# A change to a kernel

A Trainium2 kernel in raw Bass. Each change is traced through the code before it is run; then its result is given, and at the end why.

## The inputs

From the reference program:

~~~python
D_MODEL = 1024
BATCH = 1
SEQ = 512
DEPTH = 1
SB_HEADS = 8
SB_HEAD_DIM = 64
SB_WIDTH = SB_HEADS * SB_HEAD_DIM
SB_BLOCK = 128
GDN_HEADS = 4
GDN_HEAD_DIM = 128
GDN_WIDTH = GDN_HEADS * GDN_HEAD_DIM
GDN_CONV = 4
GDN_CHUNK = 64
D_MIX = SB_WIDTH + GDN_WIDTH
D_IN = 3 * SB_WIDTH + 4 * GDN_WIDTH + 2 * GDN_HEADS
PEER_HEADS = 8
PEER_NKEYS = 128
PEER_EXPERTS = PEER_NKEYS * PEER_NKEYS
PEER_DKEY = 256
PEER_HALF = PEER_DKEY // 2
PEER_TOPK = 16
PEER_TOKEN_BLOCK = 128
EPS = 1e-6
kernel_name = 'hybrid_stickbreak_gdn_peer'
_drawn_inputs = setup_inputs
def setup_inputs(seed: int = 0) -> dict:
    key = jax.random.key(seed)
    ks = jax.random.split(key, 17)
    f32 = jnp.float32
    L = DEPTH
    def nrm(k, shape, scale):
        return jax.random.normal(k, shape, f32) * scale
    def gain(k, shape):
        return 1.0 + 0.02 * jax.random.normal(k, shape, f32)
    dt = jnp.exp(jax.random.uniform(ks[8], (L, GDN_HEADS), f32, math.log(1e-3), math.log(1e-1)))
    return {
        'x': jax.random.normal(ks[0], (BATCH, SEQ, D_MODEL), f32),
        'norm1_g': gain(ks[1], (L, D_MODEL)),
        'w_in': nrm(ks[2], (L, D_MODEL, D_IN), D_MODEL ** -0.5),
        'sb_q_norm_g': gain(ks[3], (L, SB_HEAD_DIM)),
        'sb_k_norm_g': gain(ks[4], (L, SB_HEAD_DIM)),
        'sb_out_norm_g': gain(ks[5], (L, SB_HEAD_DIM)),
        'gdn_conv_w': nrm(ks[6], (L, GDN_CONV, 3 * GDN_WIDTH), GDN_CONV ** -0.5),
        'gdn_a_log': jnp.log(jax.random.uniform(ks[7], (L, GDN_HEADS), f32, 1.0, 16.0)),
        'gdn_dt_bias': dt + jnp.log(-jnp.expm1(-dt)),
        'gdn_out_norm_g': gain(ks[9], (L, GDN_HEAD_DIM)),
        'w_out': nrm(ks[10], (L, D_MIX, D_MODEL), D_MIX ** -0.5),
        'norm2_g': gain(ks[11], (L, D_MODEL)),
        'peer_w_q': nrm(ks[12], (L, D_MODEL, PEER_HEADS * PEER_DKEY), D_MODEL ** -0.5),
        'peer_keys1': nrm(ks[13], (L, PEER_HEADS, PEER_NKEYS, PEER_HALF), PEER_HALF ** -0.5),
        'peer_keys2': nrm(ks[14], (L, PEER_HEADS, PEER_NKEYS, PEER_HALF), PEER_HALF ** -0.5),
        'peer_u': nrm(ks[15], (L, PEER_EXPERTS, D_MODEL), D_MODEL ** -0.5),
        'peer_v': nrm(ks[16], (L, PEER_EXPERTS, D_MODEL), PEER_TOPK ** -0.5),
    }
def setup_inputs(seed=0):
    import zlib
    import numpy as np
    out = dict(_drawn_inputs(seed))
    spreads = {}
    factors = {'sb_q_norm_g': 5.552,
     'sb_k_norm_g': 6.448,
     'sb_out_norm_g': 3.399,
     'gdn_out_norm_g': 15.256,
     'norm2_g': 13.034}
    for name, (base, spread) in spreads.items():
        noise = np.random.default_rng([zlib.crc32(name.encode()), seed]).standard_normal(out[name].shape)
        drawn = base * np.exp(spread * noise) if base else spread * noise
        out[name] = __import__('jax').numpy.asarray(drawn.astype(out[name].dtype))
    for name, factor in factors.items():
        out[name] = (out[name] * factor).astype(out[name].dtype)
    return out
~~~

## The kernel

This version passes the check below. Parts that the changes do not touch are left out, as marked.

~~~python
import math
from contextlib import ExitStack
import concourse.bass as bass
from concourse import mybir
ALU = mybir.AluOpType
ACT = mybir.ActivationFunctionType
AX = mybir.AxisListType
F32 = mybir.dt.float32
I32 = mybir.dt.int32
U32 = mybir.dt.uint32
P = 128
D = 1024
T = 512
NT = T // P
DC = D // P
SBH, SBD = 8, 64
SBW = SBH * SBD
GH, GD = 4, 128
GW = GH * GD
CONV = 4
EPS = 1e-6
COL_GQ, COL_Z = 3 * SBW, 3 * SBW + 3 * GW
COL_AB = COL_Z + GW
PH, NKEYS, HALF, TOPK = 8, 128, 128, 16
KEY_BITS = 7
NS = 2 * PH
SEL = PH * TOPK
# ... lines 28 to 31 left out
GT = 2
NG = NT // GT
TG = GT * P
# ... lines 35 to 41 stand in the diff
WRING = [3, 2]
AT_ONCE = [4, 2, 1, 1]
# ... lines 44 to 46 left out
UH = 2
UK = UH * TOPK
NQ = P // UK
# ... lines 50 to 52 left out
CHOOSE_AT, CHOOSE_EVERY = SEL - 20, 14
LINKS = 13
def link_places():
# ... lines 56 to 67 stand in the diff
SOFT_BEFORE = 8
WEIGH_BEFORE, WEIGH_AFTER = [UK - 4, UK - 3, UK - 2], [1, 2, 3]
SOFT = {UK * (k + 1) - SOFT_BEFORE: k for k in range(UNITS)}
def spread(main, extra):
    out, j = [], 0
    for i, m in enumerate(main):
        out.append(m)
        want = len(extra) * (i + 1) // len(main)
        out += extra[j:want]
        j = want
    return out
# ... lines 79 to 81 left out
def unit_of(g, name, part, k):
    return 4 * BLOCKS[g].index(name) + 2 * part + k
def inverse(t):
    return [("bc", t, 0), ("kk", t, 0)] + [(kind, t, lv) for lv in range(NL) for kind in ("x", "y")]
# ... lines 86 to 91 left out
        for kind, behind in (("z", 0), ("r", ahead), ("o", ahead + 1), ("sp", 1)):
# ... lines 93 to 99 left out
def first_group():
    after = {0: [("ga", 0, 0)], 1: [("silu", 0, 0), ("ga", 0, 1)], 4: [("silu", 0, 3), ("sqr", 0, 0)],
# ... lines 102 to 130 stand in the diff
             11: [("sback", 2, 0), ("sback", 3, 0)]}
    for u in range(12):
        out.append(("proj", 1, u))
# ... lines 134 to 164 left out
    at = {}
# ... lines 166 to 182 left out
def banks_of(step, turn):
    kind, t, i = step
# ... lines 185 to 187 left out
    if kind in ("kk", "x", "mk", "nw", "os") or kind == "mix" and t < GT:
        return [a]
    if kind in ("qk", "y", "mv", "vn", "st"):
        return [b]
# ... lines 192 to 198 stand in the diff
        return [(a, b)[i if kind == "h2T" else "qs".index(kind)]]
    if kind in ("h2T", "q", "s"):
# ... lines 201 to 206 stand in the diff
def layer_kernel(nc, x, norm1_g, w_in, w_ab, sb_q_norm_g, sb_k_norm_g, sb_out_norm_g, gdn_conv_w, gdn_a_log,
                 gdn_dt_bias, gdn_out_norm_g, w_out, norm2_g, peer_w_q, keys_t, peer_u, peer_v, out):
# ... lines 209 to 211 left out
    w_q_d = peer_w_q[0].rearrange("(c p) n -> p c n", p=P)
# ... lines 213 to 225 left out
    with ExitStack() as ctx:
        def sb(name, shape, dt=F32):
# ... lines 228 to 230 left out
        arena = sb("arena", [P, 211 * KB])
        def at(kb, *shape):
            n = math.prod(shape)
            o = int(kb * KB)
            v = arena[:, o:o + n]
            if len(shape) == 2:
                v = v.rearrange("p (a b) -> p a b", a=shape[0])
            elif len(shape) == 3:
                v = v.rearrange("p (a b c) -> p a b c", a=shape[0], b=shape[1])
            return v
        xs = at(0, NT, D)
        S = at(189, GH, P)
        lv_mask = at(191, NL, P)
        sv = [at(194.5, GT, SBW), at(166, GT, SBW)]
# ... lines 245 to 247 left out
        wab = at(187.5, DC, 2 * GH)
        halo = at(187.75, 3 * GH, CONV - 1)
# ... lines 250 to 255 stand in the diff
        diag = [at(126, GT, P), at(178, GT, P)]
        raw = [[at(138, TG + CONV - 1), at(139.03125, TG + CONV - 1)], [at(134, TG + CONV - 1), at(135.03125, TG + CONV - 1)]]
# ... lines 258 to 270 left out
        og = [at(182, GT, GW), at(134, GT, GW)]
# ... lines 272 to 279 left out
        mixT = [at(k, DC, P) for k in (203, 207, 118, 118)]
        h2 = at(102, D)
        w_out_s = [[at(48 + 4 * c, D) for c in range(DC)], [at(k, D) for k in (194.5, 198.5, 178, 110, 114, 162, 166, 170)]]
        w_q_h = [[at(k + 4 * c, NS * HALF // 2) for c in range(DC)] for k in (16, 138)]
        w_q_s = [at(138 + 8 * c, NS * HALF) for c in range(DC)]
        keysT = at(130, NS, NKEYS)
        UB, VB = 8, 10
# ... lines 287 to 295 stand in the diff
        dots, gel, wt = (at(91 + 0.5 * i, SEL) for i in range(3))
        eidT = [at(92.5 + 0.125 * i, UK).bitcast(U32) for i in range(2 * PH // UH)]
        wT = at(93.5, UK)
# ... lines 299 to 307 left out
        g2b = at(106, D)
        qs = [at(110, NS, P), at(122, NS, P)]
        h2T = [at(k, DC, P) for k in (118, 182, 118, 118)]
# ... lines 311 to 320 left out
        cwc = sb("cwc", [P, 3 * GH, CONV])
        abc = sb("abc", [P, 2 * GH])
        st = sb("st", [P, 4, 32])
        quarter = st[:, 3, 32 - NQ:]
        ab = sb("ab", [P, NT, 2 * GH])
        gt = sb("gt", [P, 10, NT, GH])
        g_, beta, ngc, egc, nbe, ekd, etot, gt1, gt2, gt3 = (gt[:, i] for i in range(10))
        psum = ctx.enter_context(nc.psum_tensor("psum", [P, 8, 512], F32))
        bank = [psum[:, i] for i in range(8)]
        h2p = psum[:, 4:6].rearrange("p a b -> p (a b)")
        u_in = [sem(f"u_in{i}") for i in range(UB)]
        v_in = [sem(f"v_in{i}") for i in range(VB)]
        first_in = [sem(f"first_in{i}") for i in range(FIRST)]
        tail_in = [sem(f"tail_in{i}") for i in range(UB)]
        w_block_in = [[sem(f"w{g}{i}_in") for i in range(WRING[g])] for g in range(NG)]
        x_in = [sem(f"x{t}_in") for t in range(NT)]
# ... lines 337 to 344 stand in the diff
            "linked", "weighed", "gel_rdy", "z_clear", "y_half", "y_out", "last_out", "stored")}
        def filled(kind, t, i=0, slot=0):
            b, n = USE[kind, t, i, slot]
            return bank_full[b], n
        def read(kind, t, i=0, slot=0):
            b, n = USE[kind, t, i, slot]
            return bank_read[b], n
        def bank_for(kind, t, i=0, slot=0):
            return bank[USE[kind, t, i, slot][0]]
        def heads(v):
            return v.rearrange("p (h i) -> p h i", h=GH)
# ... lines 356 to 359 left out
        def linked(t, h, link):
            return s["linked"], CHOICES.index((t, h)) * LINKS + link + 1
        def of(g):
            return slice(g * GT, (g + 1) * GT)
# ... lines 364 to 377 stand in the diff
            return group, place, group * (UK // NQ) + place
        pars = [(cwc[:], gdn_conv_w),
                (abc[:, 0:GH], gdn_a_log[0].partition_broadcast(P)),
# ... lines 381 to 387 left out
        def _(sp):
            def w_block(g, b):
                block_ = BLOCK_COL[BLOCKS[g][b // 2]] // WCOLS + b % 2
                slot = b % WRING[g]
                if b >= WRING[g]:
                    sp.wait_ge(*filled("proj", g, 2 * (b - WRING[g]) + 1))
                sp.dma_start(wbuf[g][slot], w_in[block_]).then_inc(w_block_in[g][slot], 16)
            for t in range(GT):
                sp.dma_start(xs[:, t], x_d[:, t]).then_inc(x_in[t], 16)
            w_block(0, 0)
            sp.dma_start(g1c[:], norm1_g).then_inc(s["g1_in"], 16)
            sp.dma_start(wab, w_ab).then_inc(s["wab_in"], 16)
            for dst, src in pars:
                sp.dma_start(dst, src).then_inc(s["par_in"], 16)
            for b in range(1, NBLK):
# ... lines 403 to 408 stand in the diff
            sp.wait_ge(*filled("y", 1, NL - 1))
            for t in range(GT):
# ... lines 411 to 424 stand in the diff
            sp.wait_ge(*filled("ss", 1, 1))
            sp.dma_start(w_out_s[1][2], w_out_d[:, 2]).then_inc(s["wout_in"], 16)
            for t in range(GT, NT):
                sp.wait_ge(*filled("y", t, NL - 1))
                sp.wait_ge(*read("qk", t))
            for c in (3, 4):
                sp.dma_start(w_out_s[1][c], w_out_d[:, c]).then_inc(s["wout_in"], 16)
            sp.wait_ge(*filled("mk", 3))
# ... lines 433 to 443 left out
            sp.dma_start(keysT, keys_t[0].rearrange("a d n -> d a n")).then_inc(s["keys_in"], 16)
            sp.wait_ge(*filled("wo", 3, 1))
            for c in (3, 4, 5, 7):
                sp.dma_start(w_q_s[c], w_q_d[:, c]).then_inc(s["wq_in"], 16)
            for i in range(NT):
                for half in range(2 if i < NT - 1 else 1):
                    cols = slice(half * 512, (half + 1) * 512)
                    sp.wait_ge(s["y_out"], 2 * i + half + 1)
                    for q in range(NQ):
                        sp.dma_start(out_d[q * UK:(q + 1) * UK, i, cols], xs[q::NQ, i, cols]).then_inc(s["stored"], 16)
# ... lines 454 to 459 stand in the diff
                return pool.affine_select(out=dst, in_=src, compare_op=op, fill=fill, base=base,
                                          pattern=[[step, P]], channel_multiplier=cm)
            tri(ident[:], ones[:], ALU.is_equal, 0, 1, -1, 0.0).then_inc(s["ident_rdy"], 1)
# ... lines 463 to 492 left out
            pool.engine_nop().then_inc(s["consts"], 1)
            def gather_u(i, c):
# ... lines 495 to 507 stand in the diff
                    pool.wait_ge(s["wo_part"], n - FIRST + 1)
                elif n == FIRST + UB - 1:
                    pool.wait_ge(*filled("wo", 1, 1))
                if n >= FIRST + UB:
                    pool.wait_ge(s["u_free"], n - UB + 1)
# ... lines 513 to 515 left out
            def gather_v(k, j):
# ... lines 517 to 523 left out
                if TAIL <= n < TAIL + UB:
                    pool.wait_ge(s["u_free"], NT * SEL - UB + n - TAIL + 1)
                pool.indirect_dma_start(row, None, v_d,
                                        bass.IndirectOffsetOnAxis(ap=eidT[k % (2 * PH // UH)][:, at_:at_ + 1], axis=0)
                                        ).then_inc(landed, 16)
# ... lines 529 to 535 stand in the diff
                    pool.wait_ge(*filled("q", 1, 1))
                if EARLY_AT <= n < EARLY_AT + EARLY:
                    gather_v(*divmod(n - EARLY_AT, UK))
# ... lines 539 to 541 left out
        def _(pe):
# ... lines 543 to 547 left out
            def project(g, u):
                name, part, k = unit(g, u)
# ... lines 550 to 623 left out
            def delta(kind, t, i):
                g = t // GT
                tile_ = slice(t % GT * P, (t % GT + 1) * P)
                cols = [slice(h * P, (h + 1) * P) for h in range(GH)]
# ... lines 628 to 715 left out
            def step_(kind, t, i):
# ... lines 717 to 753 left out
                elif kind == "wo" and t == 1:
                    if i == 0:
                        both = [claim("wo", 1, half) for half in range(2)]
                        for a in range(2):
                            pe.wait_ge(*read("mix", 1, a))
                        for c in range(DC):
# ... lines 760 to 764 left out
                            if c < DC - 1:
                                mm.then_inc(s["wo_part"], 1)
                        mm.then_inc(filled("wo", 1, 1)[0], 1)
                elif kind == "wo":
                    ps = claim("wo", t, i)
                    for a in range(2):
                        pe.wait_ge(*read("mix", t, a))
                    if i == 0:
                        pe.wait_ge(s["wout_in"], 16 * DC * (t // GT + 1))
                    for c in range(DC):
                        mm = pe.matmul(ps, mixT[t][:, c], w_out_s[t // GT][c][:, i * 512:(i + 1) * 512], start=c == 0, stop=c == DC - 1)
# ... lines 776 to 782 stand in the diff
                elif kind == "q":
                    ps = claim("q", t, i)
# ... lines 785 to 795 stand in the diff
                    mm.then_inc(filled("q", t, i)[0], 1)
                elif kind == "s":
# ... lines 798 to 804 stand in the diff
                    delta(kind, t, i)
            def load_y(i):
# ... lines 807 to 811 left out
                for half in range(2):
                    pe.wait_ge(*read("wo", i, half))
# ... lines 814 to 850 left out
        def _(act):
# ... lines 852 to 862 left out
                    act.activation(gt2[:, tiles], gt2[:, tiles], ACT.Ln, bias=1.0).then_inc(s["gate_act"], 1)
# ... lines 864 to 872 left out
                    act.activation(lnrs[:, tiles], rs_k[:, tiles], ACT.Ln).then_inc(s["gate_act"], 1)
            def projected(g, u):
                name, part, k = unit(g, u)
# ... lines 876 to 884 left out
                else:
                    dst = sv[g] if name == "sv" else stage[name][g]
                    ins = act.copy(dst[:, k, part * WCOLS:(part + 1) * WCOLS], ps)
                ins.then_inc(read("proj", g, u)[0], 1)
            def silu(g, u):
                name, part, k = unit(g, u)
                n = UNITS_DONE.index(("proj", g, u))
                act.wait_ge(s["conv_done"], n + 1)
                dst = {"gk": gkT, "gq": gqT, "gv": gvT}[name][g][:, 2 * part + k]
                act.activation(dst, conv[g][n % 2], ACT.Silu).then_inc(s["silu_done"], 1)
            def attention(kind, t, i):
                n, g = STICKS.index((t, i)), t // GT
# ... lines 897 to 903 stand in the diff
                        act.wait_ge(s["r_ps"], n - 1)
# ... lines 905 to 910 left out
                    act.activation(e, e, ACT.Ln, bias=1.0).then_inc(s["l_rdy"], 1)
# ... lines 912 to 916 left out
                else:
                    hs, n = step_heads(t, i), AT_ONCE[t]
                    act.wait_ge(*filled("o", t, i))
                    act.copy(osb[g][:, t % GT].rearrange("p (h d) -> p h d", d=SBD)[:, hs[0]:hs[-1] + 1:2],
                             bank_for("o", t, i)[:, 0:n * SBD].rearrange("p (h d) -> p h d", d=SBD)).then_inc(read("o", t, i)[0], 1)
            def step_(kind, t, i):
                g = t // GT
                if kind == "xsq":
                    if t:
# ... lines 926 to 936 stand in the diff
                    act.wait_ge(*filled("ht", t, i))
                    act.activation(hT[t][:, i], bank_for("ht", t, i)[:, 0:TG], ACT.Copy, scale=g1c[:, i:i + 1]).then_inc(read("ht", t, i)[0], 1)
                elif kind == "proj":
# ... lines 940 to 959 left out
                elif kind == "sback":
                    act.wait_ge(*filled("sback", t, i))
                    act.activation((skT if i else sqT)[g][:, :, t % GT * P:(t % GT + 1) * P], heads(bank_for("sback", t, i)), ACT.Copy,
                                   scale=sgc[:, i:i + 1]).then_inc(read("sback", t, i)[0], 1)
# ... lines 964 to 992 left out
                elif kind == "os":
                    act.wait_ge(*filled("os", t))
# ... lines 995 to 997 left out
                    act.copy(og[g][:, t % GT], bank_for("os", t)).then_inc(read("os", t)[0], 1)
                elif kind == "osn":
                    act.drain()
                    act.activation(osb_sq[t], osb[g] if t >= GT else osb[g][:, t], ACT.Square).then_inc(s["osq_rdy"], 1)
                elif kind == "mix":
                    act.wait_ge(*filled("mix", t, i))
                    if t == 3 and i == 0:
                        act.wait_ge(*filled("wo", 2, 1))
                    gain = ggc[:] if i else sgc[:, 2:3]
                    act.activation(mixT[t][:, 4 * i:4 * i + 4], heads(bank_for("mix", t, i)), ACT.Copy, scale=gain
                                   ).then_inc(read("mix", t, i)[0], 1)
                elif kind == "h2T":
                    act.wait_ge(*filled("h2T", t, i))
                    if t == 1 and i == 0:
                        act.wait_ge(s["u_free"], FIRST)
                    elif t and i == 0:
                        act.wait_ge(*filled("q", t - 1, 3))
                    act.copy(h2T[t][:, 4 * i:4 * i + 4], heads(bank_for("h2T", t, i))).then_inc(read("h2T", t, i)[0], 1)
                elif kind == "q":
                    act.wait_ge(*filled("q", t, i))
# ... lines 1018 to 1028 stand in the diff
                v = gates[k * UK // SEL % 2][:, k * UK % SEL:k * UK % SEL + UK]
                act.wait_ge(*linked(k * UH // PH, k * UH % PH + UH - 1, 7))
                act.activation(v, v, ACT.Exp).then_inc(s["e_out"], 1)
            def finish(i):
                for half in range(2):
                    if half:
                        act.wait_ge(s["v_free"], SEL * (i + 1))
                    else:
# ... lines 1037 to 1043 stand in the diff
                    for b in (4, 5):
                        act.wait_ge(bank_read[b], BEFORE_USES[b])
                for half in range(2):
                    ins = act.copy(bank[4 + half], h2[:, half * 512:(half + 1) * 512])
                ins.then_inc(s["h2p_rdy"], 1)
            def gelu(k):
                c = slice(k % (SEL // UK) * UK, (k % (SEL // UK) + 1) * UK)
                act.wait_ge(s["u_free"], (k + 1) * UK)
# ... lines 1052 to 1073 left out
        def _(dve):
            def rsqrt(dst, v, n, add):
                t = st[:, 2, 0:dst.shape[-1]]
                w = st[:, 1, 0:dst.shape[-1]]
                dve.tensor_scalar(w, v, n, add, ALU.mult, ALU.add)
                dve.drain()
                dve.tensor_scalar(dst.bitcast(I32), w.bitcast(I32), 1, None, ALU.arith_shift_right)
                dve.drain()
                dve.tensor_scalar(dst.bitcast(I32), dst.bitcast(I32), -1.0, float(0x5F3759DF), ALU.mult, ALU.add)
                dve.drain()
                for _ in range(3):
                    dve.tensor_tensor(t, dst, dst, ALU.mult)
                    dve.drain()
                    dve.scalar_tensor_tensor(t, t, -0.5, w, ALU.mult, ALU.mult)
# ... lines 1088 to 1101 stand in the diff
                    for i in range(2):
                        dve.wait_ge(*filled("mix", 1, i))
                for k in range(GT):
                    ins = dve.tensor_scalar(diag[g][:, k], ident[:], xsc[:, n + k:n + k + 1], None, ALU.mult)
                ins.then_inc(s["diag_rdy"], 1)
            def conv_unit(g, u):
                name, part, k = unit(g, u)
# ... lines 1109 to 1136 left out
                    dve.scalar_tensor_tensor(gt2[:, tiles], gt1[:, tiles], -1.0, gt1[:, tiles], ALU.mult, ALU.min).then_inc(s["gate_dve"], 1)
# ... lines 1138 to 1159 left out
            def lengths(g, i):
# ... lines 1161 to 1165 left out
                dst = (rq if i else rs_k)[:, of(g)].rearrange("p t h -> p (t h)")
# ... lines 1167 to 1173 left out
            def norm_heads(v, sq, extra):
                if len(v.shape) == 3:
                    v, sq = (a.rearrange("p t (h d) -> p (t h) d", d=SBD) for a in (v, sq))
                else:
                    v, sq = (a.rearrange("p (h d) -> p h d", d=SBD) for a in (v, sq))
                n = v.shape[1]
                ss, rs = st[:, 3, 0:n], st[:, 0, 0:n]
# ... lines 1181 to 1196 left out
            def delta(kind, t, i):
# ... lines 1198 to 1203 left out
                    dve.tensor_tensor(decT[t], heads(bank_for("bc", t)), causal_add[:].unsqueeze(1).to_broadcast([P, GH, P]), ALU.add
                                      ).then_inc(read("bc", t)[0], 1)
                    dve.wait_ge(s["silu_done"], 12 * g + 4)
                    dve.wait_ge(*filled("bc", t, 0, 1))
                    dve.tensor_tensor(kbT[t], gkT[g][:, :, tile_], heads(bank_for("bc", t, 0, 1)), ALU.mult
                                      ).then_inc(read("bc", t, 0, 1)[0], 1)
# ... lines 1210 to 1212 left out
                    dve.tensor_tensor(AT_[t], heads(bank_for("kk", t)), decT[t], ALU.mult).then_inc(read("kk", t)[0], 1)
# ... lines 1214 to 1217 left out
                    dve.tensor_tensor(attnT[t], heads(bank_for("qk", t)), decT[t], ALU.mult).then_inc(read("qk", t)[0], 1)
# ... lines 1219 to 1249 left out
                elif kind == "st":
# ... lines 1251 to 1254 left out
                    dve.tensor_tensor(S, S, heads(bank_for("st", t)), ALU.add).then_inc(read("st", t)[0], 1)
                    dve.drain()
                    dve.engine_nop().then_inc(s["s_rdy"], 1)
                elif kind == "on":
                    both = t < GT
                    n = GH + SBH if both else GH
# ... lines 1261 to 1268 stand in the diff
                    if both:
                        dve.wait_ge(s["osq_rdy"], t + 1)
                        dve.tensor_reduce(st[:, 3, GH:n], osb_sq[t].rearrange("p (h d) -> p h d", h=SBH), AX.X, ALU.add)
# ... lines 1272 to 1274 left out
                    if both:
                        v = osb[g][:, t % GT].rearrange("p (h d) -> p h d", h=SBH)
# ... lines 1277 to 1282 stand in the diff
                        ins = dve.scalar_tensor_tensor(og[g][:, t % GT, c], og[g][:, t % GT, c], rs[:, h:h + 1], ztok[g][:, t % GT, c],
                                                       ALU.mult, ALU.mult)
                    ins.then_inc(s["on_rdy"], 1)
            def norm2(t):
                xt = xs[:, t]
                if t >= 1:
                    dve.wait_ge(s["h2p_rdy"], t)
# ... lines 1290 to 1300 stand in the diff
                    scale_x(t)
                elif kind == "proj" and unit(t, i)[0] in CHANNELS:
# ... lines 1303 to 1307 left out
                elif kind == "sn":
                    dve.wait_ge(s["sq_rdy"], NORMED.index(("sn", t, i)) + 1)
                    v, sq = stage["sk" if i else "sq"][g], squares[g]
                    if g == 0:
                        v, sq = v[:, t], sq[:, t]
                    norm_heads(v, sq, 1.0 if i else SBD ** -0.5).then_inc(s["snorm"], 1)
# ... lines 1314 to 1317 left out
                    norm_heads(osb[g] if t >= GT else osb[g][:, t], osb_sq[t], 1.0).then_inc(s["osn_rdy"], 1)
                elif kind == "add":
# ... lines 1320 to 1338 stand in the diff
                    for a in range(2):
# ... lines 1340 to 1421 left out
                dve.tensor_tensor_reduce(row, row, h2p, 1.0, 0.0, ALU.mult, ALU.add, dots[:, c:c + 1]).then_inc(s["u_free"], 1)
# ... lines 1423 to 1438 left out
def kernel(**inputs):
# ... lines 1440 to 1453 left out
    for name in ("x", "norm1_g", "w_in", "w_ab", "sb_q_norm_g", "sb_k_norm_g", "sb_out_norm_g", "gdn_conv_w", "gdn_a_log",
# ... lines 1455 to 1457 left out
        args.append(nc.dram_tensor(f"in_{name}", v.shape, _mybir.dt.from_np(v.dtype), kind="ExternalInput").ap())
# ... lines 1459 to 1462 left out
~~~

## The check

Each version is built for the chip and then run in the instruction-level simulator with its race detector on. The run must end, and the outputs must be finite and agree with the reference within bounds. A version can fail by a data race, a semaphore race, a deadlock, NaN or inf, wrong values, a read of memory that it has not written, or a refusal by the build. The simulator fills memory that was never written with NaN and refuses most reads of bytes that still belong to an earlier tile.

## Change 1, to the kernel above

~~~diff
--- before.py
+++ after.py
@@ -35,7 +35,7 @@
 BLOCK_COL = {"gq": COL_GQ, "gk": COL_GQ + GW, "gv": COL_GQ + 2 * GW, "z": COL_Z,
              "sq": 0, "sk": SBW, "sv": 2 * SBW}
 CHANNELS = ("gq", "gk", "gv")
-BLOCKS = [["gk", "gq", "gv", "z", "sk", "sq", "sv"], ["sk", "sq", "sv", "gk", "gq", "gv", "z"]]
+BLOCKS = [["gk", "gq", "gv", "sk", "sq", "sv", "z"], ["sk", "sq", "sv", "gk", "gq", "gv", "z"]]
 WCOLS = 256
 NBLK = 2 * len(BLOCKS[0])
 NUNIT = 2 * NBLK
@@ -56,12 +56,12 @@
     at = {}
     first = {(i, h): (i - 1) * SEL + CHOOSE_AT + CHOOSE_EVERY * h for i in range(1, NT) for h in range(PH)}
     first.update({(0, h): 24 + CHOOSE_EVERY * (h - 3) for h in range(3, PH)})
-    first[0, 2] = 9
+    first[0, 2] = 11
     for choice, n in first.items():
         for link in range(LINKS):
             at.setdefault(n + link, []).append(choice + (link,))
     for link in range(LINKS):
-        at.setdefault(1 + link // 2, []).append((0, 1, link))
+        at.setdefault(2 + link // 2, []).append((0, 1, link))
     return at
 LINK_AT = link_places()
 CHOICES = [(0, 0)] + sorted({choice[:2] for links in LINK_AT.values() for choice in links})
@@ -102,29 +102,31 @@
              5: [("ss", 0, 0), ("silu", 0, 4), ("ga", 0, 2)], 8: [("silu", 0, 7), ("sqr", 0, 1)],
              9: [("ss", 0, 1), ("silu", 0, 8)],
              10: [("silu", 0, 9), ("qk", 0, 0), ("qk", 1, 0)], 13: [("mv", 0, 0)], 14: [("mv", 1, 0), ("mk", 0, 0)],
-             15: [("mk", 1, 0)], 18: [("sn", 0, 1)], 19: [("sn", 1, 1)], 20: [("sback", 0, 1)],
-             21: [("sback", 1, 1)], 22: [("sn", 0, 0)], 23: [("sn", 1, 0)], 24: [("sback", 0, 0)], 25: [("sback", 1, 0)]}
-    head, late = [], []
+             15: [("mk", 1, 0), ("sn", 0, 1)], 16: [("sn", 1, 1)], 17: [("sback", 0, 1)], 18: [("sback", 1, 1), ("sn", 0, 0)],
+             19: [("sn", 1, 0)], 20: [("sback", 0, 0)], 21: [("sback", 1, 0), ("z", 0, 0), ("z", 0, 1)],
+             22: [("sp", 0, 0), ("r", 0, 0), ("sp", 0, 1), ("nw", 0, 0)], 23: [("r", 0, 1), ("vn", 0, 0), ("o", 0, 0)],
+             24: [("o", 0, 1), ("osn", 0, 0), ("os", 0, 0), ("st", 0, 0)], 25: [("on", 0, 0)],
+             26: [("mix", 0, 0), ("og", 0, 0)], 27: [("mix", 0, 1), ("nw", 1, 0)]}
+    first, second = inverse(0), inverse(1)
+    out = [("xsq", 0, 0), ("xsc", 0, 0)] + [("ht", 0, i) for i in range(DC)]
     for u in range(NUNIT):
-        at = head if u <= 5 else late
-        at.append(("proj", 0, u))
-        at += after[u] if u in after else [("silu", 0, u - 1)] if 1 <= u <= 12 else []
-    chains = []
-    for a, b in zip(inverse(0), inverse(1)):
-        chains += [a, b]
-    out = [("xsq", 0, 0), ("xsc", 0, 0)] + [("ht", 0, i) for i in range(DC)] + head + spread(late, chains)
-    out += [("z", 0, 0), ("z", 0, 1), ("nw", 0, 0), ("sp", 0, 0), ("r", 0, 0), ("vn", 0, 0), ("sp", 0, 1), ("r", 0, 1),
-            ("o", 0, 0), ("os", 0, 0), ("o", 0, 1), ("osn", 0, 0), ("on", 0, 0), ("nw", 1, 0), ("st", 0, 0),
-            ("z", 1, 0), ("z", 1, 1), ("sp", 1, 0), ("sp", 1, 1), ("mix", 0, 0), ("mix", 0, 1), ("r", 1, 0),
-            ("wo", 0, 0), ("add", 0, 0), ("wo", 0, 1), ("add", 0, 1), ("n2", 0, 0), ("vn", 1, 0), ("z", 1, 2),
-            ("os", 1, 0), ("st", 1, 0), ("h2T", 0, 0), ("h2T", 0, 1), ("r", 1, 1), ("sp", 1, 2), ("z", 1, 3), ("q", 0, 0),
-            ("sp", 1, 3), ("s", 0, 0), ("choose", 0, 0), ("o", 1, 0), ("o", 1, 1), ("r", 1, 2), ("o", 1, 2),
-            ("r", 1, 3), ("o", 1, 3), ("osn", 1, 0), ("on", 1, 0)]
-    out += [("q", 0, 1), ("s", 0, 1), ("mix", 1, 0), ("mix", 1, 1), ("wo", 1, 0), ("wo", 1, 1), ("add", 1, 0), ("add", 1, 1),
-            ("n2", 1, 0), ("xsq", 1, 0), ("q", 0, 2), ("s", 0, 2)]
-    return out + [("h2T", 1, 0), ("h2T", 1, 1), ("q", 1, 0), ("s", 1, 0), ("q", 1, 1), ("s", 1, 1)]
-HELD = {("st", 1, 0): 1, ("add", 1, 0): 8, ("add", 1, 1): 8, ("n2", 1, 0): 8}
+        out.append(("proj", 0, u))
+        out += after[u] if u in after else [("silu", 0, u - 1)] if 1 <= u <= 12 else []
+        out += first[u - 6:u - 5] if u >= 6 else []
+        out += second[u - 7:u - 6] if u >= 7 else []
+    out += [("wo", 0, 0), ("add", 0, 0), ("wo", 0, 1), ("add", 0, 1), ("n2", 0, 0), ("vn", 1, 0), ("z", 1, 0),
+            ("os", 1, 0), ("sp", 1, 0), ("z", 1, 1), ("h2T", 0, 0), ("h2T", 0, 1), ("st", 1, 0), ("sp", 1, 1), ("q", 0, 0),
+            ("r", 1, 0), ("s", 0, 0), ("choose", 0, 0), ("z", 1, 2), ("r", 1, 1), ("o", 1, 0), ("z", 1, 3), ("o", 1, 1),
+            ("sp", 1, 2), ("r", 1, 2), ("sp", 1, 3), ("o", 1, 2), ("r", 1, 3), ("o", 1, 3), ("osn", 1, 0), ("on", 1, 0), ("og", 1, 0),
+            ("q", 0, NQ), ("s", 0, NQ), ("mix", 1, 0), ("mix", 1, 1), ("wo", 1, 0), ("wo", 1, 1), ("add", 1, 0), ("add", 1, 1),
+            ("n2", 1, 0), ("q", 0, 1), ("s", 0, 1), ("xsq", 1, 0)]
+    return out + [("h2T", 1, 0), ("h2T", 1, 1), ("q", 1, 0), ("q", 1, 1), ("s", 1, 0), ("s", 1, 1), ("q", 0, 2), ("s", 0, 2)]
+HELD = {("st", 1, 0): 0, ("on", 1, 0): 0, ("og", 1, 0): 0, ("add", 1, 0): 8, ("add", 1, 1): 8, ("n2", 1, 0): 10}
 LAST_QUERIES = {26: ("q", 0, 3), 27: ("s", 0, 3), 28: ("q", 1, 2), 29: ("s", 1, 2), 30: ("q", 1, 3), 31: ("s", 1, 3)}
+def queries(t, i):
+    if t == 0 and i in (0, NQ):
+        return range(2 * (i // NQ), 2 * (i // NQ) + 2)
+    return range(4 * i, 4 * i + 4)
 def second_group():
     out = [("ht", 1, i) for i in range(DC)]
     norms = {5: [("sn", 2, 1)], 7: [("sback", 2, 1)], 8: [("sback", 3, 1)], 9: [("sn", 2, 0)],
@@ -192,7 +194,7 @@
     if kind == "z":
         return [(STICKS.index((t, i)) % 3) + (0 if t < GT else 1)]
     if kind == "o":
-        return [3 if t < GT else 0]
+        return [7 if t == 0 else 3 if t == 1 else 0]
     if kind == "wo" and t < GT:
         return [(a, b)[i]]
     if t == 0 and (kind == "h2T" or kind in ("q", "s") and i == 0):
@@ -201,6 +203,8 @@
         return [turn % 4]
     if kind in ("mix", "wo") or kind == "sback" and t >= GT:
         return [2 + turn % 2]
+    if t == 0 and kind == "proj" and i >= 22:
+        return [2 + i % 2]
     if kind in ("ht", "proj", "ss", "sback") or kind == "ga" and i != 1:
         return [turn % 4 if t == 0 or kind == "sback" else 2 + turn % 2]
     return []
@@ -250,6 +254,8 @@
         rs_k, rq, rq2, brs, lnrs = (at(188 + 0.0625 * i, NT, GH) for i in range(5))
         xsc, xss = at(188.375, NT), at(188.5625, NT)
         ea, nea = at(188.4375, GH), at(188.5, GH)
+        eps, ss0 = at(188.625, 1), at(188.640625, 1)
+        xss2, xroot = at(188.65625, NT), at(188.6875, NT)
         hT = [at(16, DC, TG), at(138, DC, TG)]
         wbuf = [[at(24 + 8 * i, DC, WCOLS) for i in range(3)], [at(146 + 8 * i, DC, WCOLS) for i in range(2)]]
         junk = [[at(16, D), at(20, D)], [at(170, D), at(174, D)]]
@@ -287,9 +293,9 @@
         TAIL = NT * SEL - UK
         v_row = [at(16 + 4 * i if i < 8 else 203 + 4 * (i - 8), D) for i in range(VB)]
         u_row = [at(48 + 4 * i, D) for i in range(UB)]
-        FIRST = 8
-        first_row = [at(k, D) for k in (122, 126, 174, 80, 84, 170, 178, 182)]
-        EARLY, EARLY_AT = 8, 29
+        FIRST = 9
+        first_row = [at(k, D) for k in (203, 174, 80, 84, 122, 126, 170, 178, 182)]
+        EARLY, EARLY_AT = 10, 24
         zrows = [at(80, UK * ZG), at(84.5, UK * ZG)]
         eid = [at(89 + 0.5 * i, SEL).bitcast(U32) for i in range(2)]
         gates = [at(90 + 0.5 * i, SEL) for i in range(2)]
@@ -337,8 +343,8 @@
         bank_full = [sem(f"bank{b}_full") for b in range(8)]
         bank_read = [sem(f"bank{b}_read") for b in range(8)]
         s = {n: sem(n) for n in (
-            "ident_rdy", "consts", "g1_in", "par_in", "wab_in", "wout_in", "wo_part", "wq_in", "keys_in", "g2_in",
-            "xss_rdy", "diag_rdy", "conv_done", "silu_done", "gsq_rdy", "rs_rdy", "gate_dve", "gate_act",
+            "ident_rdy", "consts", "g1_in", "par_in", "wab_in", "wout_in", "wo_part", "wq_in", "wq_far_in", "keys_in", "g2_in",
+            "xss_rdy", "eps_rdy", "x0_rdy", "root_rdy", "ss0_rdy", "xss2_rdy", "root2_rdy", "diag_rdy", "conv_done", "silu_done", "gsq_rdy", "rs_rdy", "gate_dve", "gate_act",
             "sq_rdy", "snorm", "qd_rdy", "decT_add", "dec_rdy", "s_rdy", "on_rdy", "osq_rdy", "osn_rdy",
             "l_rdy", "sp_rdy", "r_ps",
             "h2_rdy", "h2p_rdy", "e_out", "u_free", "v_free",
@@ -364,14 +370,14 @@
         def u_place(n):
             if n < FIRST:
                 return first_row[n], first_in[n], 1
-            return u_row[n % UB], u_in[n % UB], (n - FIRST) // UB + 1
+            return u_row[(n - FIRST) % UB], u_in[(n - FIRST) % UB], (n - FIRST) // UB + 1
         def v_place(n):
             m = n - TAIL
             if m < 0:
                 return v_row[n % VB], v_in[n % VB], n // VB + 1, n - VB + 1
             s_, turn_ = m % (VB + UB), m // (VB + UB)
             if s_ < UB:
-                return u_row[s_], tail_in[s_], turn_ + 1, n - VB - UB + 1 if turn_ else 0
+                return u_row[(NT * SEL + s_ - FIRST) % UB], tail_in[s_], turn_ + 1, n - VB - UB + 1 if turn_ else 0
             return v_row[s_ - UB], v_in[s_ - UB], TAIL // VB + turn_ + 1, n - VB - UB + 1
         def unit_rows(j):
             group, place = j % NQ, j // NQ
@@ -403,6 +409,7 @@
                 w_block(0, b)
             for t in range(GT, NT):
                 sp.dma_start(xs[:, t], x_d[:, t]).then_inc(x_in[t], 16)
+            sp.dma_start(keysT, keys_t[0].rearrange("a d n -> d a n")).then_inc(s["keys_in"], 16)
             for c in range(5, DC):
                 sp.dma_start(w_out_s[0][c], w_out_d[:, c]).then_inc(s["wout_in"], 16)
             sp.wait_ge(*filled("y", 0, NL - 1))
@@ -411,14 +418,13 @@
                 sp.wait_ge(*read("qk", t))
             for c in range(5):
                 sp.dma_start(w_out_s[0][c], w_out_d[:, c]).then_inc(s["wout_in"], 16)
+            sp.wait_ge(*filled("os", 0))
+            sp.dma_start(g2b, norm2_g[0].partition_broadcast(P)).then_inc(s["g2_in"], 16)
             sp.wait_ge(*filled("proj", 0, NUNIT - 1))
             sp.wait_ge(*filled("sback", 1, 0))
             for half in range(2):
                 for c in range(DC):
-                    sp.dma_start(w_q_h[half][c], w_q_d[:, c, half * NS // 2 * HALF:(half + 1) * NS // 2 * HALF]).then_inc(s["wq_in"], 16)
-            sp.dma_start(keysT, keys_t[0].rearrange("a d n -> d a n")).then_inc(s["keys_in"], 16)
-            sp.wait_ge(*filled("os", 0))
-            sp.dma_start(g2b, norm2_g[0].partition_broadcast(P)).then_inc(s["g2_in"], 16)
+                    sp.dma_start(w_q_h[half][c], w_q_d[:, c, half * NS // 2 * HALF:(half + 1) * NS // 2 * HALF]).then_inc(s["wq_far_in" if half else "wq_in"], 16)
             sp.wait_ge(*filled("q", 1, 3))
             for b in range(NBLK):
                 w_block(1, b)
@@ -454,6 +460,7 @@
             sp.wait_ge(s["stored"], 16 * 2 * NQ * NT)
         @block.gpsimd
         def _(pool):
+            pool.memset(eps, EPS).then_inc(s["eps_rdy"], 1)
             pool.memset(ones[:], 1.0)
             pool.drain()
             def tri(dst, src, op, base, cm, step, fill):
@@ -495,13 +502,16 @@
                 n = i * SEL + c
                 if c % TOPK == 0:
                     pool.wait_ge(*linked(i, c // TOPK, 11))
-                if n == 0:
+                if n == 1:
+                    pool.wait_ge(*filled("z", 1, SBH // AT_ONCE[1] - 1))
+                elif n == 2:
+                    pool.wait_ge(*filled("os", 1))
+                    pool.wait_ge(*filled("st", 1))
+                elif n == 4:
                     pool.wait_ge(*filled("o", 1, SBH // AT_ONCE[1] - 1))
-                elif n == 3:
-                    pool.wait_ge(*filled("st", 1))
-                elif n == 5:
+                elif n == 6:
                     pool.wait_ge(s["on_rdy"], 2)
-                elif n == 6:
+                elif n == 7:
                     for half in range(2):
                         pool.wait_ge(*filled("mix", 1, half))
                 elif FIRST <= n < FIRST + UB - 1:
@@ -529,7 +539,7 @@
             for n in range(NT * SEL + LAG):
                 if n < NT * SEL:
                     gather_u(*divmod(n, SEL))
-                if n == UK // 2:
+                if n == FIRST + UB:
                     pool.memset(zrows[0], 0.0)
                     pool.memset(zrows[1], 0.0).then_inc(s["z_clear"], 1)
                 if n == EARLY_AT:
@@ -776,7 +786,7 @@
                     mm.then_inc(filled("wo", t, i)[0], 1)
                 elif kind == "h2T":
                     ps = claim("h2T", t, i)
-                    pe.wait_ge(s["h2_rdy"], t + 1)
+                    pe.wait_ge(s["h2_rdy"], 2 * t + i + 1)
                     for c in range(4):
                         mm = pe.transpose(ps[:, c * P:(c + 1) * P], h2[:, (4 * i + c) * P:(4 * i + c + 1) * P], ident[:])
                     mm.then_inc(filled("h2T", t, i)[0], 1)
@@ -785,11 +795,11 @@
                     if i == 0:
                         for a in range(2):
                             pe.wait_ge(*read("h2T", t, a))
-                    if i % 2 == 0:
-                        pe.wait_ge(s["wq_in"], 16 * DC * (3 if t >= GT else 1 + i // 2))
-                    for j in range(4 * i, 4 * i + 4):
+                    if i in (0, 2):
+                        pe.wait_ge(s["wq_far_in" if i and t < GT else "wq_in"], 16 * DC * (2 if t >= GT else 1))
+                    for j in queries(t, i):
                         for c in range(DC):
-                            w = w_q_s[c] if t >= GT else w_q_h[i // 2][c]
+                            w = w_q_s[c] if t >= GT else w_q_h[j // (NS // 2)][c]
                             at_ = j if t >= GT else j % (NS // 2)
                             mm = pe.matmul(ps[:, j % 4 * P:(j % 4 + 1) * P], w[:, at_ * HALF:(at_ + 1) * HALF], h2T[t][:, c],
                                            start=c == 0, stop=c == DC - 1)
@@ -798,7 +808,7 @@
                     ps = claim("s", t, i)
                     pe.wait_ge(*read("q", t, i))
                     pe.wait_ge(s["keys_in"], 16 * (t // GT + 1))
-                    for j in range(4 * i, 4 * i + 4):
+                    for j in queries(t, i):
                         mm = pe.matmul(ps[:, j % 4 * NKEYS:(j % 4 + 1) * NKEYS], qs[t % 2][:, j], keysT[:, j], start=True, stop=True)
                     mm.then_inc(filled("s", t, i)[0], 1)
                 elif kind in ("bc", "kk", "qk", "x", "y", "mk", "mv", "nw", "vn", "os", "st"):
@@ -897,7 +907,7 @@
                 width = (t + 1) * AT_ONCE[t] * P
                 if kind == "z":
                     e = ez[g][n % 2][:, 0:width]
-                    if n == 0:
+                    if n in (0, 2):
                         act.preload_act_table_set("natural_log_exp_and_others")
                     act.wait_ge(*filled("z", t, i))
                     if n >= 2 and g == 0:
@@ -926,11 +936,39 @@
                         for i in range(2):
                             act.wait_ge(*filled("mix", 1, i))
                         act.wait_ge(s["u_free"], FIRST)
+                    if t == 0:
+                        act.preload_act_table_set("natural_log_exp_and_others")
                     for k in range(0 if t else 1, GT):
                         n = GT * t + k
                         act.wait_ge(x_in[n], 16)
                         ins = act.activation(junk[t][k], xs[:, n], ACT.Square, accum_out=xss[:, n:n + 1])
                     ins.then_inc(s["xss_rdy"], 1)
+                elif kind == "xsc":
+                    v = slice(GT * t, GT * t + GT)
+                    if t == 0:
+                        act.wait_ge(s["eps_rdy"], 1)
+                        act.wait_ge(s["x0_rdy"], 1)
+                    act.drain()
+                    act.activation(xroot[:, v], xss[:, v], ACT.Ln, bias=eps, scale=1.0 / D)
+                    act.drain()
+                    act.activation(xroot[:, v], xroot[:, v], ACT.Exp, scale=-0.5).then_inc(s["root_rdy"], 1)
+                elif kind == "add":
+                    if t == 0:
+                        act.wait_ge(*read("wo", t, i))
+                        act.activation(h2[:, i * 512:(i + 1) * 512], xs[:, t, i * 512:(i + 1) * 512], ACT.Square,
+                                       accum_out=xss2[:, 0:1] if i else ss0).then_inc(s["xss2_rdy" if i else "ss0_rdy"], 1)
+                    elif i:
+                        for half in range(2):
+                            act.wait_ge(*read("wo", t, half))
+                        act.activation(mixT[t].rearrange("p c q -> p (c q)"), xs[:, t], ACT.Square, accum_out=xss2[:, t:t + 1]
+                                       ).then_inc(s["xss2_rdy"], 1)
+                elif kind == "n2":
+                    if t == 0:
+                        act.wait_ge(s["ss0_rdy"], 2)
+                    act.drain()
+                    act.activation(xroot[:, t:t + 1], xss2[:, t:t + 1], ACT.Ln, bias=eps if t else ss0, scale=1.0 / D)
+                    act.drain()
+                    act.activation(xroot[:, t:t + 1], xroot[:, t:t + 1], ACT.Exp, scale=-0.5).then_inc(s["root2_rdy"], 1)
                 elif kind == "ht":
                     if t == 0 and i == 0:
                         act.wait_ge(s["g1_in"], 16)
@@ -1018,11 +1056,15 @@
                     if t >= 2:
                         act.wait_ge(*linked(t - 2, PH - 1, 3))
                     elif t == 1 and i == 0:
-                        act.wait_ge(s["u_free"], 2)
-                    act.copy(qs[t % 2][:, 4 * i:4 * i + 4], heads(bank_for("q", t, i))).then_inc(read("q", t, i)[0], 1)
+                        act.wait_ge(s["u_free"], 6)
+                    js = queries(t, i)
+                    act.copy(qs[t % 2][:, js[0]:js[-1] + 1], heads(bank_for("q", t, i))[:, js[0] % 4:js[-1] % 4 + 1]
+                             ).then_inc(read("q", t, i)[0], 1)
                 elif kind == "s":
                     act.wait_ge(*filled("s", t, i))
-                    act.copy(qs[t % 2][:, 4 * i:4 * i + 4], heads(bank_for("s", t, i))).then_inc(read("s", t, i)[0], 1)
+                    js = queries(t, i)
+                    act.copy(qs[t % 2][:, js[0]:js[-1] + 1], heads(bank_for("s", t, i))[:, js[0] % 4:js[-1] % 4 + 1]
+                             ).then_inc(read("s", t, i)[0], 1)
                     if t == 0 and i == 0:
                         load_h2(0)
             def soft(k):
@@ -1037,7 +1079,7 @@
                         act.wait_ge(s["y_half"], i + 1)
                     act.copy(xs[:, i, half * 512:(half + 1) * 512], bank[6 + half]).then_inc(s["y_out"], 1)
             def load_h2(i):
-                act.wait_ge(s["h2_rdy"], i + 1)
+                act.wait_ge(s["h2_rdy"], 2 * (i + 1))
                 if i:
                     act.wait_ge(s["u_free"], i * SEL)
                 else:
@@ -1088,14 +1130,27 @@
                     dve.drain()
                     dve.scalar_tensor_tensor(dst, t, 1.5, dst, ALU.add, ALU.mult)
                     dve.drain()
+            def polish(dst, seed, w):
+                t = st[:, 2, 0:dst.shape[-1]]
+                dve.scalar_tensor_tensor(t, seed, -0.5, w, ALU.mult, ALU.mult)
+                dve.drain()
+                dve.tensor_tensor(t, t, seed, ALU.mult)
+                dve.drain()
+                dve.scalar_tensor_tensor(dst, t, 1.5, seed, ALU.add, ALU.mult)
+                dve.drain()
             def scale_x(g):
                 n = GT * g
                 if g == 0:
                     dve.wait_ge(x_in[0], 16)
-                    dve.tensor_tensor_reduce(junk[0][0], xs[:, 0], xs[:, 0], 1.0, 0.0, ALU.mult, ALU.add, xss[:, 0:1])
+                    dve.tensor_tensor_reduce(junk[0][0], xs[:, 0], xs[:, 0], 1.0, 0.0, ALU.mult, ALU.add, xss[:, 0:1]
+                                             ).then_inc(s["x0_rdy"], 1)
                 dve.wait_ge(s["xss_rdy"], g + 1)
                 dve.drain()
-                rsqrt(xsc[:, n:n + GT], xss[:, n:n + GT], 1.0 / D, EPS)
+                w = st[:, 1, 0:GT]
+                dve.tensor_scalar(w, xss[:, n:n + GT], 1.0 / D, EPS, ALU.mult, ALU.add)
+                dve.drain()
+                dve.wait_ge(s["root_rdy"], g + 1)
+                polish(xsc[:, n:n + GT], xroot[:, n:n + GT], w)
                 if g == 0:
                     dve.wait_ge(s["ident_rdy"], 1)
                 else:
@@ -1261,8 +1316,6 @@
                     ss, rs = st[:, 3, 0:GH], st[:, 0, 0:GH]
                     dve.wait_ge(*read("os", t))
                     dve.wait_ge(s["rs_rdy"], 2 * g + 2)
-                    for u in range(unit_of(g, "z", 0, 0), unit_of(g, "z", 1, 1) + 1):
-                        dve.wait_ge(*read("proj", g, u))
                     dve.drain()
                     dve.tensor_reduce(ss, heads(og_sq[t]), AX.X, ALU.add)
                     dve.drain()
@@ -1277,6 +1330,12 @@
                         dve.tensor_tensor(v, v, st[:, 0, GH:n].unsqueeze(2).to_broadcast([P, SBH, SBD]), ALU.mult
                                           ).then_inc(s["osn_rdy"], 1)
                     dve.tensor_tensor(rs, rs, rq[:, t], ALU.mult)
+                    if not both:
+                        delta("og", t, 0)
+                elif kind == "og":
+                    rs = st[:, 0, 0:GH]
+                    for part in range(2):
+                        dve.wait_ge(*read("proj", g, unit_of(g, "z", part, t % GT)))
                     dve.drain()
                     for h in range(GH):
                         c = slice(h * GD, (h + 1) * GD)
@@ -1290,11 +1349,16 @@
                     dve.wait_ge(*filled("h2T", t - 1, 1))
                 if t == 0:
                     dve.wait_ge(s["g2_in"], 16)
+                dve.wait_ge(s["xss2_rdy"], t + 1)
+                w = st[:, 1, 0:1]
+                dve.scalar_tensor_tensor(w, xss2[:, t:t + 1], 1.0 / D, eps if t else ss0, ALU.mult, ALU.add)
                 dve.drain()
-                dve.tensor_tensor_reduce(h2, xt, xt, 1.0, 0.0, ALU.mult, ALU.add, st[:, 3, 0:1])
-                dve.drain()
-                rsqrt(st[:, 0, 0:1], st[:, 3, 0:1], 1.0 / D, EPS)
-                dve.scalar_tensor_tensor(h2, xt, st[:, 0, 0:1], g2b, ALU.mult, ALU.mult).then_inc(s["h2_rdy"], 1)
+                dve.wait_ge(s["root2_rdy"], t + 1)
+                polish(st[:, 0, 0:1], xroot[:, t:t + 1], w)
+                for half in range(2):
+                    cols = slice(half * 512, (half + 1) * 512)
+                    dve.scalar_tensor_tensor(h2[:, cols], xt[:, cols], st[:, 0, 0:1], g2b[:, cols], ALU.mult, ALU.mult
+                                             ).then_inc(s["h2_rdy"], 1)
             def step_(kind, t, i):
                 g = t // GT
                 if kind == "xsc":
@@ -1320,19 +1384,22 @@
                     dve.wait_ge(*filled("wo", t, i))
                     xv = xs[:, t, i * 512:(i + 1) * 512]
                     dve.tensor_tensor(xv, xv, bank_for("wo", t, i), ALU.add).then_inc(read("wo", t, i)[0], 1)
+                    if t == 0 and i == 0:
+                        dve.wait_ge(s["ss0_rdy"], 1)
+                        dve.tensor_scalar(ss0, ss0, 1.0 / D, EPS, ALU.mult, ALU.add).then_inc(s["ss0_rdy"], 1)
                 elif kind == "n2":
                     norm2(t)
                 elif kind == "choose":
                     for link in range(LINKS):
                         choose(0, 0, link)
-                elif kind in ("bc", "kk", "qk", "x", "y", "st", "on"):
+                elif kind in ("bc", "kk", "qk", "x", "y", "st", "on", "og"):
                     delta(kind, t, i)
             def choose(t, h, link):
                 c = slice(h * TOPK, (h + 1) * TOPK)
                 scores = [qs[t % 2][:, 2 * h + a] for a in range(2)]
                 into_id = eid[t % 2]
                 if link == 0:
-                    dve.wait_ge(*read("s", t, h // 2))
+                    dve.wait_ge(*read("s", t, NQ if (t, h) == (0, 1) else h // 2))
                 else:
                     dve.wait_ge(*linked(t, h, link - 1))
                 if link == 0:
~~~

### Trace

1. The diff, hunk by hunk.
- `BLOCKS[0]`: "z" moves last; units gk 0–3, gq 4–7, gv 8–11, sk 12–15, sq 16–19, sv 20–23, z 24–27.
- `link_places`: choices (0,2) and (0,1) start later.
- `first_group`, `HELD`, `queries`: new order, new kind "og", split queries for tile 0 (i = 0 and i = NQ = 4).
- `banks_of`: "o" of tile 0 in bank 7; proj units ≥ 22 in banks 2 and 3.
- New `eps`, `ss0`, `xss2`, `xroot` at 188.625–188.70 KB.
- `FIRST` 9, `first_row` gains 203, `EARLY` 10, `EARLY_AT` 24.
- Eight new semaphores, one of them in `first_in`; `u_place` and `v_place` re-indexed.
- SP: `keysT` loaded early, `g2b` earlier, `wq_far_in`.
- Pool: `eps` memset, new gather waits, `zrows` memset at n = 17.
- PE: `h2_rdy` counted in halves, new `wq` waits, `queries`.
- ACT: table preloads, "xsc", "add", "n2"; `u_free` 6; `load_h2` count.
- DVE: `polish`, `scale_x`, "og" split from "on", `norm2`, the `ss0` update, the `choose` wait.

2. New scalars. With the arena in units of 256 floats, `xss` covers 188.5625–188.578, `eps` 188.625–188.629, `ss0` 188.641–188.645, `xss2` 188.656–188.672, `xroot` 188.6875–188.703, and `S` starts at 189. They are disjoint. `eps` is written by Pool; ACT waits `eps_rdy` in "xsc" at t = 0. DVE reads `eps` only in `norm2(t≥1)`, after having passed `root_rdy`, which follows that wait.

3. `ss0_rdy`. ACT's Square into `ss0` raises it to 1; DVE waits 1, rescales in place and raises it to 2; ACT "n2" waits 2. One incrementer per value. In `norm2(0)` DVE reads `ss0` after its own in-place write; the "add" (0,1) instruction lies between, and the printed lines show no drain. The Trainium skill (VectorE: DVE Perf Modes) states that one intervening DVE op removes the stale read, so the chip is covered; the detector's view of it remains a risk.

4. `h2` at 102–106 as ACT's junk output for t = 0. ACT waits `read("wo", 0, i)`, behind PE's "wo", "mix" and "on". DVE rewrites `h2` after `xss2_rdy` 1 (second half) and `ss0_rdy` 1 (first half). Both writes are ordered. `h2_rdy` now rises twice per tile: PE waits 1, 2 for tile 0 and 7, 8 for tile 3; `load_h2` waits 2, 4, 6, 8. The counts agree.

5. `mixT[t]` as junk for t ≥ 1. ACT waits `read("wo", t, half)` for both halves, so PE has finished with it. `mixT[1]` is 207–211, which is `v_row[9]`; with `EARLY` 10, `gather_v` now writes it early. Pool waits `filled("q", 1, 1)` at `EARLY_AT`; that follows "h2T" 1, `h2_rdy` 3, `xss2_rdy` 2, which is the junk write itself. Closed by that chain. `v_row[8]` at 203 is `first_row[0]`, read by DVE at n = 0; Pool at n = 17 waits `u_free` ≥ 10, so that read is complete before the gather at n = 32.

6. `first_row[0]` at 203 is `mixT[0]`. The gather at n = 0 waits `linked(0, 0, 11)`, behind "s" 0, "q" 0, "h2T" 0 and the "wo" 0 reads. Ordered. Rows 122 and 126 (n = 4, 5) wait on the last "o" of tile 1, as before; `qs[1]` at 122 is written after `u_free` 6, which covers rows 0–5.

7. `u_place`. n = 9 takes slot 0 (48–52 = `w_out_s[0][0]`) under `wo_part` ≥ 1; n = 16 takes slot 7 under `filled("wo", 1, 1)`; n = 17 takes slot 0 again under `u_free` ≥ 10, the read of n = 9. Tail: s_ = 0 gives slot (512 − 9) % 8 = 7, last used by n = 504; the wait is `u_free` ≥ 505. It matches. The `zrows` memset at 80–89 overlays rows n = 2, 3 and follows the same `u_free` ≥ 10.

8. `wq_in`. In the old code PE waited 128 on the one semaphore that all sixteen DMAs raise; now half 0 gives `wq_in` 128, half 1 `wq_far_in` 128, and the eight `w_q_s` loads bring `wq_in` to 256 = 16·8·2. ("q", 0, 4) uses j = 2, 3 in half 0, and follows ("q", 0, 0), which waited. Sound.

9. `keysT` at 130–138 is now loaded after the last `w_block(0, 13)`, whose wait is `filled("proj", 0, 21)`. Group 0 buffers in that range: `diag[0]` is 126–127, `raw[0]` starts at 138. `conv[0]` and the other group 0 buffers are declared in lines 258–270, which are left out, so no overlap can be shown. `raw[1]` and `og[1]` at 134 belong to group 1 and come after. The load of `w_out_s[0][5..7]` sits behind the same wait, 21, which now names an sv unit; what lay at 68–80 is also left out.

10. `g2b` at 106 keeps its wait `filled("os", 0)`. SP reaches it after `filled("y", 1, NL−1)`. The inverse chain has 2 + 2·NL steps, one per unit from u = 6 or 7; `lv_mask` spans 191–194.5, so NL = 7 and 16 steps, ending at u = 21 and 22. "nw" 0 follows in `after[22]`, after `first` has ended. All weight blocks are issued before these waits, with block 13 needing only unit 21, so no cycle through SP arises.

11. Placement against data. ("sn", 0, 1) at `after[15]` follows sk units 12–15; sq units are (part, k): 16 (0,0), 17 (0,1), 18 (1,0), 19 (1,1). ("sn", 0, 0) at `after[18]` needs k = 0, both parts: 16 and 18, done. ("sn", 1, 0) at 19, done. ("o", 0, 0) at `after[23]` needs sv k = 0: units 20, 22. ("og", 0, 0) at `after[26]` waits units 24 and 26; ("og", 1) waits 25 and 27. In `after[26]` ("mix", 0, 0) precedes "og" but is the attention half; ("mix", 0, 1) comes at 27. PE's waits for "mix" are left out.

12. `rs = st[:, 0, 0:GH]` carried from "on" to "og". Between ("on", 0) and ("og", 0): proj 26 (ACT Silu), "mix"; no DVE `rsqrt`, the inverse chains having ended. For tile 1 the two are adjacent, with equal `HELD` values. `norm2(0)` writes `st[:, 0, 0:1]` outside both windows. "og" drains before reading `rs`. `on_rdy` rises once per tile in "og"; for t ≥ 2 through `delta("og", t, 0)`.

13. `xroot` reuse. ("xsc", 1) writes `xroot[:, 2:4]`; ("n2", 2) rewrites column 2 after `read("wo", 2, ·)`, far behind DVE's `polish`. ("n2", 0) rewrites column 0 after `ss0_rdy` 2, behind DVE's `scale_x(0)`. Where ("xsc", 1) is scheduled lies in lines left out; ACT's own drain orders it after "xsq" 1. Values: exp(−½·ln w) with one Newton step squares a seed error near 1e-5. For t = 0, w = xss2/D + (ss0/D + EPS), the full mean. Table switches for Gelu and Silu are placed by the compiler, per the Trainium skill (ScalarE: Activation LUTs).

14. Banks. Bank 7 for "o" 0 is claimed through `USE`, before `load_y` uses banks 6–7 behind the "wo" reads. Units ≥ 22 keep off banks 0 and 1, which "z" 0 uses. Choice (0,1) waits `read("s", 0, 4)`, which writes `qs[0][:, 2:4]`, its two score columns.

15. Weighing. No printed line gives a race, a miscounted wait or a cycle. The riskiest new accesses are the early `keysT` load, whose neighbours are left out, and the gather into `v_row[9]` over `mixT[1]`, closed by `pool.wait_ge(*filled("q", 1, 1))`. The forecast is a pass, with a race in the omitted layout as the next likeliest outcome.

Verdict before the run: it passes the check (chance of passing: 57 in 100).

### Result

The version failed with a data race.

~~~text
RaceCondition: Single-core race (core 0)
WRITE(arena) without proper synchronization with prior op WRITE(arena) that updates wq_in to 192, but this WRITE only waited on wq_in >= 128. The prior op is SDMA packets on HWDGE queue of SP (qSPDynamicHW) engines 0,1,2,3,4,5,6,7,8,9,10,11,12,13,14,15 (#80 on engine 0).
Prior Instruction I-174 :  SP DMACopy out=[dt.float32@arena_set+47616:[[54016, 128], [1, 2048]]] in=[dt.float32@in_peer_w_q_set+1572864:[[2048, 128], [1, 2048]]] queue=qSPDynamicHW mode=Copy oob_is_err=True cce_op=AluOpType.bypass single_packet=False ant_dge_precooked=True  update:S[wq_in]+=16
Current Instruction I-9529 : ACT Activation wait:S[bank3_read]>=61 out=[dt.float32@arena_set+30208:[[54016, 128], [1, 1024]], dt.float32@arena_set+48298:[[54016, 128], [1, 1]]] in=[dt.float32@arena_set+2048:[[54016, 128], [1, 1024]], 0, 1, 0] func=ActivationFunctionType.Square  update:S[xss2_rdy]++1
~~~

## Trying a fix

The prior write is SP's DMA to `arena` offset 47616. 47616/256 is 186, so it fills `w_q_s[6]`, 186 to 194, and takes `wq_in` to 192. The current ACT write squares `xs[:, 2]` (offset 2048) in "add", t = 2; its accumulator output at 48298 is `xss2[:, 2:3]`. Its junk output at 30208 is `mixT[2]`, outside the DMA. ACT is known only to follow `wq_in` 128. The line `xss2, xroot = at(188.65625, NT), at(188.6875, NT)` and the `eps` line above it set this off: the scalars live through tile 3's norm, under a row of the second weight load. A wait would not do, since the load destroys `eps`, and the sums would damage weights. A repair needs storage outside the arena for `xss2`, `xroot`, `eps` and, for the same reason of place, `ss0`.

~~~diff
--- before.py
+++ after.py
@@ -255,6 +255,7 @@
         xsc, xss = at(188.375, NT), at(188.5625, NT)
         ea, nea = at(188.4375, GH), at(188.5, GH)
-        eps, ss0 = at(188.625, 1), at(188.640625, 1)
-        xss2, xroot = at(188.65625, NT), at(188.6875, NT)
+        roots = sb("roots", [P, 2 + 2 * NT])
+        eps, ss0 = roots[:, 0:1], roots[:, 1:2]
+        xss2, xroot = roots[:, 2:2 + NT], roots[:, 2 + NT:2 + 2 * NT]
         hT = [at(16, DC, TG), at(138, DC, TG)]
         wbuf = [[at(24 + 8 * i, DC, WCOLS) for i in range(3)], [at(146 + 8 * i, DC, WCOLS) for i in range(2)]]
~~~

The four names keep their shapes, and their columns 0, 1, 2 to 5 and 6 to 9 are disjoint, so no arena transfer can reach them. All semaphores and counts stay. The new tensor needs 40 bytes per partition before padding; the space left beside the 211 KB arena is not printed, though it likely suffices. The junk writes into `mixT[2]` and `mixT[3]`, both at 118, rest on a partly left-out order and could hide a second fault. A pass is somewhat more likely. Chance of passing: 68 in 100.

The patched version failed with a data race.

~~~text
RaceCondition: Single-core race (core 0)
WRITE(arena) without proper synchronization with prior op WRITE(arena) which is Activation instruction #389, but this WRITE is only synchronized with Activation instructions through #388.
Prior Instruction I-9529 : ACT Activation wait:S[bank3_read]>=61 out=[dt.float32@arena_set+30208:[[54016, 128], [1, 1024]], dt.float32@roots_set+4:[[10, 128], [1, 1]]] in=[dt.float32@arena_set+2048:[[54016, 128], [1, 1024]], 0, 1, 0] func=ActivationFunctionType.Square  update:S[xss2_rdy]++1
Current Instruction I-9532 : ACT Activation wait:S[bank3_full]>=61 out=[dt.float32@arena_set+30208:[[54016, 128], [1, 512]]] in=[dt.float32@psum_set+1024:[[4096, 128], [1, 512]], 0, dt.float32@sgc_set+2:[[3, 128], [1, 1]], 0] func=ActivationFunctionType.Copy  update:S[bank2_read]++1
~~~

### A second try, on top of the first

The first fault is gone: the accumulator output is now in `roots`, and the fault it hid shows. The prior write, ACT instruction 389, is "add" for t = 2, whose junk output is offset 30208, 118 KB, `mixT[2]`. The current write is the 512 values of `mixT[3]` in ("mix", 3, 0), also at 118 in `mixT = [at(k, DC, P) for k in (203, 207, 118, 118)]`. It waits `bank3_full` 61, PE's ("wo", 2, 1), which comes before the junk write, so it covers ACT only through 388. Change 1's Square into `mixT[t]` set this off: its own queue does not order the two writes. A repair can put a completion point between them. A drain behind the Square also orders later ACT writes to 118, such as `h2T[2]` and `h2T[3]`; one before "mix" would serve only that pair.

~~~diff
--- before.py
+++ after.py
@@ -964,4 +964,5 @@
                         act.activation(mixT[t].rearrange("p c q -> p (c q)"), xs[:, t], ACT.Square, accum_out=xss2[:, t:t + 1]
                                        ).then_inc(s["xss2_rdy"], 1)
+                        act.drain()
                 elif kind == "n2":
                     if t == 0:
~~~

The drain completes the Square before ACT issues any later write to 118, so ("mix", 3, 0) and ("mix", 3, 1) are ordered behind it. It waits on no other engine, changes no count and uses no space, so it closes no cycle. The remaining risk is the tile 3 Square: were `h2T[2]` written before it, the junk would destroy queries' input. The order is left out, but the list likely puts "add" first. A pass is likely. Chance of passing: 77 in 100.

The patched version passed the check.

The runs confirm both faults: moving the four names removes the first race, and `act.drain()` removes the second; nothing was run on a chip. The patch cures both. Its drain also runs at t = 1, where `mixT[1]` lies apart and neither race arose.

"A repair needs storage outside the arena" is too strong: arena bytes that nothing else writes up to the last use of the names would do too, but the printed lines do not show whether any are free. "The scalars live through tile 3's norm" does not hold for `ss0`, last read in `norm2(0)`. "Would serve only that pair" is wrong: a drain before "mix", another place to mend, orders tile 2's Square before every later ACT write, but not tile 3's. That "add" of tile 3 precedes `h2T[2]` is a guess at left-out lines.

## Why change 1 failed

The first race rests on a rule of the Trainium skill (DMA: Bandwidth & Descriptors): a DMA's data has landed only once its full semaphore increment has arrived. PE's later wait for 256 at ("q", 2, 0) comes too late for ACT's "add". Before the change the sum of `norm2` lay in `st[:, 3, 0:1]`, outside every load.

The second race needs completion, not issue order: the check does not take ACT's queue as ordering two of its writes to the same bytes. Before the change ACT did nothing in "add", and its earlier write to 118, "mix" of tile 2, was complete before PE's "wo" 2, on which "mix" of tile 3 waits.

A chip would be harmed by the first fault too (not run there).

The trace in hindsight. Step 2 went wrong: "`S` starts at 189. They are disjoint." It compared the new scalars only with each other and with their neighbours `xss` and `S`. Step 8 counted "the eight `w_q_s` loads" without computing their ranges. Step 2's closure on `eps` fails for tiles 2 and 3, since it checked the first write only. Step 13 cleared ACT's write of `xroot` column 2, which lies inside `w_q_s[6]` too.

For `mixT[2]` and `mixT[3]`, step 5 asked only whether PE had finished with them. It did not note that `mixT[2]` and `mixT[3]` share 118, so that ACT's own next write needs an order as well; the first try's run shows that this fails. Step 15 sought the race in omitted layout, while the overlaps of both races stand in printed lines. The patched version mends both.

To carry over. When a change adds names to a hand-overlaid arena, expand every `at(...)` list, including large late loads such as `w_q_s`, and test each range against the new names up to their last read. Free space between declared neighbours shows nothing about later phases. A junk output is a write like any other: order it against the next write to those bytes, on ACT also when that write is ACT's own.
